# A change to a kernel

A Trainium2 kernel in Tile for eight cores. Each change is traced through the code before it is run; then its result is given, and at the end why.

## The inputs

From the reference program:

~~~python
D_MODEL = 1024
BATCH = 1
SEQ = 2048
DEPTH = 1
N_ATTN_HEADS = 4
ATTN_HEAD_DIM = 64
ATTN_V_DIM = 2 * ATTN_HEAD_DIM
ATTN_WIDTH = N_ATTN_HEADS * ATTN_V_DIM
LRU_WIDTH = D_MODEL - ATTN_WIDTH
LRU_BLOCKS = 8
LRU_BLOCK_DIM = LRU_WIDTH // LRU_BLOCKS
LRU_CONV_WIDTH = 4
LRU_CONV_LEFT = 2
LRU_C = 8.0
N_DIRECTIONS = 2
IN_WIDTH = 3 * ATTN_WIDTH + 2 * LRU_WIDTH
D_FF = 2816
FFN_CONV_WIDTH = 3
FFN_CONV_LEFT = (FFN_CONV_WIDTH - 1) // 2
Q_BLOCK = 128
NORM_EPS = 1e-6
kernel_name = "hymba_diffattn_rglru_convglu_encoder"
_drawn_inputs = setup_float32
def setup_float32(seed: int = 0) -> dict:
    key = jax.random.key(0)
    ks = jax.random.split(key, 24)
    f32 = jnp.float32
    def nrm(k, shape, scale):
        return jax.random.normal(k, shape, f32) * scale
    a0 = jax.random.uniform(ks[12], (DEPTH, N_DIRECTIONS, LRU_WIDTH), f32, 0.9, 0.999)
    s0 = a0 ** (1.0 / LRU_C)
    lru_lambda = jnp.log(s0) - jnp.log1p(-s0)
    return {
        "x": jax.random.normal(ks[0], (BATCH, SEQ, D_MODEL), f32),
        "attn_norm_g": 1.0 + nrm(ks[1], (DEPTH, D_MODEL), 0.02),
        "w_in": nrm(ks[2], (DEPTH, D_MODEL, IN_WIDTH), D_MODEL ** -0.5),
        "lambda_q1": nrm(ks[3], (DEPTH, ATTN_HEAD_DIM), 0.1),
        "lambda_k1": nrm(ks[4], (DEPTH, ATTN_HEAD_DIM), 0.1),
        "lambda_q2": nrm(ks[5], (DEPTH, ATTN_HEAD_DIM), 0.1),
        "lambda_k2": nrm(ks[6], (DEPTH, ATTN_HEAD_DIM), 0.1),
        "subln_g": 1.0 + nrm(ks[7], (DEPTH, ATTN_V_DIM), 0.02),
        "lru_conv_w": nrm(ks[8], (DEPTH, LRU_CONV_WIDTH, LRU_WIDTH), LRU_CONV_WIDTH ** -0.5),
        "lru_conv_b": nrm(ks[9], (DEPTH, LRU_WIDTH), 0.02),
        "lru_w_a": nrm(ks[10], (DEPTH, N_DIRECTIONS, LRU_BLOCKS, LRU_BLOCK_DIM, LRU_BLOCK_DIM), LRU_BLOCK_DIM ** -0.5),
        "lru_b_a": nrm(ks[11], (DEPTH, N_DIRECTIONS, LRU_WIDTH), 0.1),
        "lru_w_x": nrm(ks[13], (DEPTH, N_DIRECTIONS, LRU_BLOCKS, LRU_BLOCK_DIM, LRU_BLOCK_DIM), LRU_BLOCK_DIM ** -0.5),
        "lru_b_x": nrm(ks[14], (DEPTH, N_DIRECTIONS, LRU_WIDTH), 0.1),
        "lru_lambda": lru_lambda,
        "w_out": nrm(ks[15], (DEPTH, D_MODEL, D_MODEL), D_MODEL ** -0.5),
        "ffn_norm_g": 1.0 + nrm(ks[16], (DEPTH, D_MODEL), 0.02),
        "w_up": nrm(ks[17], (DEPTH, D_MODEL, 2 * D_FF), D_MODEL ** -0.5),
        "ffn_conv_w": nrm(ks[18], (DEPTH, FFN_CONV_WIDTH, 2 * D_FF), FFN_CONV_WIDTH ** -0.5),
        "ffn_conv_b": nrm(ks[19], (DEPTH, 2 * D_FF), 0.02),
        "w_down": nrm(ks[20], (DEPTH, D_FF, D_MODEL), D_FF ** -0.5),
        "final_norm_g": 1.0 + nrm(ks[21], (D_MODEL,), 0.02),
    }
def setup_float32(seed=0):
    import zlib
    import numpy as np
    out = dict(_drawn_inputs(seed))
    spreads = {}
    factors = {'lambda_q1': 3.932,
     'lambda_k1': 2.854,
     'lambda_q2': 8.0,
     'subln_g': 5.196,
     'lru_b_a': 5.804,
     'lru_b_x': 4.545,
     'ffn_norm_g': 4.282,
     'ffn_conv_b': 4.373,
     'final_norm_g': 2.746}
    for name, (base, spread) in spreads.items():
        noise = np.random.default_rng([zlib.crc32(name.encode()), seed]).standard_normal(out[name].shape)
        drawn = base * np.exp(spread * noise) if base else spread * noise
        out[name] = __import__('jax').numpy.asarray(drawn.astype(out[name].dtype))
    for name, factor in factors.items():
        out[name] = (out[name] * factor).astype(out[name].dtype)
    return out
def setup_inputs():
    return {k: jnp.asarray(v).astype(jnp.bfloat16) for k, v in setup_float32(0).items()}
~~~

## The kernel

This version passes the check below.

~~~python
import numpy as np
import ml_dtypes
import concourse.bass as bass
import concourse.tile as tile
from concourse.kernels.custom_comms.operand import get_peer_info
from concourse.libnrt import ArmIdentity
from concourse import mybir
BF = mybir.dt.bfloat16
F32 = mybir.dt.float32
AF = mybir.ActivationFunctionType
ALU = mybir.AluOpType
AX = mybir.AxisListType
GROUPS = [list(range(8))]
EPS = 1e-6
D = 1024
S = 2048
DFF = 2816
KB = 1024
def input_shard_spec():
    ch = ("core_a", "core_b", "hbm")
    return {
        "x": (None, ch, None),
        "lru_conv_w": (None, None, ch),
        "lru_conv_b": (None, ch),
        "lru_w_a": (None, None, ch, None, None),
        "lru_b_a": (None, None, ch),
        "lru_w_x": (None, None, ch, None, None),
        "lru_b_x": (None, None, ch),
        "lru_lambda": (None, None, ch),
    }
def _tables():
    bf = ml_dtypes.bfloat16
    t = np.arange(S)
    hi, lo = (t // 128) * 128.0, (t % 128) * 1.0
    one, zero = np.ones(S), np.zeros(S)
    aug = np.zeros((8, 3, 5, S), np.float32)
    corr = np.zeros((8, 128, 128), np.float32)
    sc = np.zeros((8, 4), np.float32)
    j = np.arange(128)[:, None]
    i = np.arange(128)[None, :]
    for r in range(8):
        c = 8.0 * 2.0 ** (-2 * (r // 2 + 1))
        aug[r, 0] = np.stack([-c * hi, -c * lo, one, one, zero])
        aug[r, 1] = -aug[r, 0]
        aug[r, 1, 2:4] = -1.0
        aug[r, 2] = np.stack([one, one, c * hi, c * lo, one])
        corr[r] = -2.0 * c * np.maximum(j - i, 0)
        sc[r] = [1.0 - r % 2, -(r % 2), 0.0 if r == 0 else 1.0, 0.0 if r == 7 else 1.0]
    return aug.astype(bf), corr.astype(bf), sc
def kernel(tc, ins, outs):
    nc = tc.nc
    with tc.tile_pool(name="sb", bufs=1) as sb, tc.tile_pool(
        name="ps", bufs=1, space=bass.MemoryType.PSUM
    ) as ps:
        ET = mybir.EngineType
        with tc.manual_schedule(engines={ET.PE, ET.Activation, ET.DVE, ET.Pool, ET.SP}):
            _body(tc, nc, ins, outs, sb, ps)
def _body(tc, nc, ins, outs, sb, ps):
    pe, act, dve, pool, sp = nc.tensor, nc.scalar, nc.vector, nc.gpsimd, nc.sync
    cnt = [0]
    def T(shape, dt, off, name):
        cnt[0] += 1
        n = f"{name}_{cnt[0]}"
        return sb.tile(shape, dt, offset=off, name=n, tag=n)
    def P(shape, bank, name, dt=F32):
        cnt[0] += 1
        n = f"{name}_{cnt[0]}"
        return ps.tile(shape, dt, offset=bank * 2048, name=n, tag=n)
    cur = [0]
    def C(shape, dt, name):
        size = int(np.prod(shape[1:])) * (2 if dt == BF else 4)
        size = (size + 31) // 32 * 32
        t = T(shape, dt, cur[0], name)
        cur[0] += size
        return t
    pid = nc.partition_id()
    aug_np, corr_np, sc_np = _tables()
    id_d = nc.inline_tensor(np.eye(128).astype(ml_dtypes.bfloat16), name="id_tab")
    aug_d = nc.inline_tensor(aug_np, name="aug_tab")
    sc_d = nc.inline_tensor(sc_np, name="sc_tab")
    ct_d = nc.inline_tensor(corr_np, name="corr_tab")
    rowmax_d = nc.dram_tensor("rowmax", [16, 128], BF)
    halo_d = nc.dram_tensor("halo_rows", [8, 2, D], BF)
    ident_t = C([128, 128], BF, "ident")
    corr_t = C([128, 128], BF, "corr")
    ident, corr = ident_t[:], corr_t[:]
    ident2t = C([128, 64], BF, "ident2t")
    eps = C([128, 2], F32, "eps")
    sct = C([128, 4], F32, "sct")
    gatt = C([128, 8], BF, "gatt")
    gatt32 = C([128, 8], F32, "gatt32")
    gffn = C([128, 8], BF, "gffn")
    gffn32 = C([128, 8], F32, "gffn32")
    gsub = C([128, 1], BF, "gsub")
    gsub32 = C([128, 1], F32, "gsub32")
    gfin = C([128, D], BF, "gfin")
    cwr = C([44, 4, 128], BF, "cwr")
    cw32 = C([128, 4, 44], F32, "cw32")
    lpar = C([128, 8], BF, "lpar")
    lpar32 = C([128, 8], F32, "lpar32")
    kk = C([128, 6], F32, "kk")
    wga = C([128, 2, 64], BF, "wga")
    wgx = C([128, 2, 64], BF, "wgx")
    dg = C([128, 4, 128], BF, "dg")
    lq = C([128, 4, 64], BF, "lq")
    lp = C([128, 2, 64], F32, "lp")
    ls = C([128, 4], F32, "ls")
    fac = C([128, 1], F32, "fac")
    ssq = C([128, 4], F32, "ssq")
    mhalf = C([128, 4], F32, "mhalf")
    half = C([128, 1], F32, "half")
    rs = C([128, 16], F32, "rs")
    rso = C([128, 8], F32, "rso")
    fss = C([128, 8], F32, "fss")
    ones2 = C([128, 2], BF, "ones2")
    nmx = C([128, 2], BF, "nmx")
    gd = C([1, 4], F32, "gd")
    flag = C([1, 1], mybir.dt.int32, "flag")
    mxb = C([128, 16], F32, "mxb")
    nmax = C([128, 16], BF, "nmax")
    nmaxT = C([16, 128], BF, "nmaxT")
    hcol = C([128, 8, 2], BF, "hcol")
    O_WOUT = 9 * KB
    assert cur[0] <= O_WOUT, cur[0]
    O_WUP = O_WOUT + 16 * KB
    O_WDN = O_WUP + 88 * KB
    O_R = O_WDN + 44 * KB
    cur[0] = O_R
    rQ = C([128, 8, 512], BF, "rQ")
    QR = C([128, 8, 256], BF, "QR")
    V = C([128, 16, 129], BF, "V")
    O_PT = cur[0]
    cur[0] += 6 * KB
    oS = [C([128, 8, 128], BF, "oS") for _ in range(2)]
    O_CS = cur[0]
    cS = [C([128, 8, 128], BF, "cS") for _ in range(2)]
    yr = C([128, 4, 256], BF, "yr")
    O_YSD = cur[0]
    ysd = C([64, 8, 256], BF, "ysd")
    xm = C([128, 2, D], BF, "xm")
    O_X2 = cur[0]
    x2 = C([128, 2, D], F32, "x2")
    O_TMP = cur[0]
    rG = T([64, 8, 256], BF, O_X2, "rG")
    win = T([128, 8, 2560], BF, O_WUP, "win")
    o = O_WUP + 44 * KB
    hT = T([128, 8, 256], BF, o, "hT")
    xs = T([128, 2, D], BF, o + 4 * KB, "xs")
    junk = T([128, 2, D], BF, o + 8 * KB, "junk")
    sV = T([128, 8, 2, 129], BF, o + 12 * KB, "sV")
    o = O_WUP + 66 * KB
    sX = T([64, 8, 256], BF, o, "sX")
    sG = T([64, 8, 256], BF, o + 4 * KB, "sG")
    sQ = T([64, 8, 512], BF, o + 8 * KB, "sQ")
    x = ins["x"]
    w_in = ins["w_in"]
    act.dma_start(out=lpar[:, 7:8], in_=ins["lru_lambda"].rearrange("o d c -> (d c) o"))
    act.dma_start(out=ident, in_=id_d[:, :])
    for t in range(2):
        sp.dma_start(out=xm[:, t, :], in_=x[0, t * 128 : (t + 1) * 128, :])
    sp.dma_start(out=gatt[:], in_=ins["attn_norm_g"][0, :].rearrange("(k p) -> p k", p=128))
    def load_win(c0, n):
        sp.dma_start(
            out=win[:, :, c0 : c0 + n], in_=w_in[0, :, c0 : c0 + n].rearrange("(k p) c -> p k c", p=128)
        )
    for c0 in (1536, 1792, 2048, 2304):
        load_win(c0, 256)
    for c0 in (0, 512):
        load_win(c0, 256)
    for i, nm in enumerate(("lambda_q1", "lambda_k1", "lambda_q2", "lambda_k2")):
        sp.dma_start(out=lq[:, i, :], in_=ins[nm][:, :].to_broadcast([128, 64]))
    pool.dma_start(out=lpar[0:64, 0:4], in_=ins["lru_conv_w"][0].rearrange("t c -> c t"))
    for d in range(2):
        pool.dma_start(out=lpar[64 * d : 64 * d + 64, 4:5], in_=ins["lru_conv_b"].rearrange("o c -> c o"))
    pool.dma_start(out=lpar[:, 5:6], in_=ins["lru_b_a"].rearrange("o d c -> (d c) o"))
    pool.dma_start(out=lpar[:, 6:7], in_=ins["lru_b_x"].rearrange("o d c -> (d c) o"))
    pool.dma_start(out=wga[0:64], in_=ins["lru_w_a"][0, :, 0].rearrange("d i j -> i d j"))
    pool.dma_start(out=wgx[0:64], in_=ins["lru_w_x"][0, :, 0].rearrange("d i j -> i d j"))
    warm = T([128, 512], BF, O_PT, "warm")
    dve.memset(warm[:], 0.0)
    dve.memset(eps[:, 0:1], EPS)
    dve.memset(mhalf[:], -0.5)
    dve.memset(half[:], 0.5)
    xr = T([128, S + 4], BF, O_WDN, "xr")
    dve.memset(xr[64:128, :], 0.0)
    dve.memset(ones2[:], 0.0)
    dve.memset(ones2[0:64, 0:1], 1.0)
    dve.memset(ones2[64:128, 1:2], 1.0)
    pw = P([128, 512], 7, "pwarm")
    def warmup(n):
        for _ in range(n):
            pe.matmul(pw[:], warm[:, 0:128], warm[:], start=True, stop=True)
    warmup(16)
    def rstd(ap, eps=EPS):
        if eps:
            pool.tensor_scalar(ap, ap, eps, None, ALU.add)
        pool.tensor_tensor(ap, ap, mhalf[:, 0 : ap.shape[1]], ALU.pow)
    act.activation(junk[:, 0, :], xm[:, 0, :], AF.Square, scale=D**-0.5, accum_out=ssq[:, 0:1])
    dve.tensor_tensor_reduce(
        junk[:, 1, :], xm[:, 1, :], xm[:, 1, :], 1.0 / D, EPS, ALU.mult, ALU.add, ssq[:, 1:2]
    )
    dve.tensor_copy(gatt32[:], gatt[:])
    dve.tensor_copy(kk[:, 0:1], lpar[:, 7:8])
    act.activation(kk[:, 1:2], kk[:, 0:1], AF.Abs)
    act.activation(kk[:, 1:2], kk[:, 1:2], AF.Exp, scale=-1.0)
    act.activation(kk[:, 1:2], kk[:, 1:2], AF.Ln, bias=1.0)
    rstd(ssq[:, 0:1])
    rstd(ssq[:, 1:2], 0.0)
    for t in range(2):
        dve.tensor_scalar(xs[:, t, :], xm[:, t, :], ssq[:, t : t + 1], None, ALU.mult)
    for t in range(2):
        tp = [P([128, 4, 128], 2 * t + e, "tp", BF) for e in range(2)]
        for e in range(2):
            for k in range(4):
                pe.transpose(tp[e][:, k, :], xs[:, t, (4 * e + k) * 128 : (4 * e + k + 1) * 128], ident)
        for k in range(4):
            for e in range(2):
                dst, g = hT[:, 4 * e + k, t * 128 : (t + 1) * 128], gatt32[:, 4 * e + k : 4 * e + k + 1]
                if e:
                    act.activation(dst, tp[e][:, k, :], AF.Copy, scale=g)
                else:
                    dve.tensor_scalar(dst, tp[e][:, k, :], g, None, ALU.mult)
    warmup(6)
    for t_ in (wga, wgx, dg):
        dve.memset(t_[64:128], 0.0)
    dve.memset(xr[0:64, 0:2], 0.0)
    dve.memset(xr[0:64, S + 2 : S + 4], 0.0)
    dve.memset(sV[:, :, :, 128:129], 1.0)
    dve.tensor_scalar(kk[:, 2:3], kk[:, 0:1], -1.0, 0.0, ALU.mult, ALU.max)
    dve.tensor_tensor(kk[:, 3:4], kk[:, 1:2], kk[:, 2:3], ALU.add)
    dve.tensor_scalar(kk[:, 4:5], kk[:, 3:4], -4.0, None, ALU.mult)
    dve.tensor_scalar(kk[:, 5:6], kk[:, 3:4], 4.0, None, ALU.mult)
    kneg, kpos = kk[:, 4:5], kk[:, 5:6]
    nbk = [0]
    def proj(c0, name):
        nbk[0] += 1
        pg = P([128, 256], 4 + nbk[0] % 4, name)
        for k in range(8):
            pe.matmul(pg[:], win[:, k, c0 : c0 + 128], hT[:, k, :], start=k == 0, stop=k == 7)
        return pg
    def proj_qk(m):
        pg = proj(128 * m, "pq")
        for e in range(2):
            dve.tensor_copy(sQ[:, 2 * m + e, 0:256], pg[64 * e : 64 * e + 64, :])
        pg = proj(512 + 128 * m, "pk")
        for e in range(2):
            act.copy(sQ[:, 2 * m + e, 256:512], pg[64 * e : 64 * e + 64, :])
    def proj_v(t):
        nbk[0] += 1
        pv = P([128, 4, 128], 6 + t, "pv")
        for k in range(8):
            pe.matmul(
                pv[:], hT[:, k, t * 128 : (t + 1) * 128], win[:, k, 1024:1536], start=k == 0, stop=k == 7
            )
        for c in range(2):
            dve.tensor_copy(sV[:, c::2, t, 0:128], pv[:])
    def alltoall(dst, src, pattern="R p S c -> S p R c", **kw):
        with tc.collective(replica_groups=GROUPS, shared_outs=[dst], sems=1) as cc:
            (recv,) = cc.sems
            cc.remote_dma_broadcast_einops(dst, src, remote_sem=recv, rearrange=pattern, **kw)
            cc.wait_inc(recv, 16, acquire=[dst])
    xcb = T([128, S], BF, O_WDN + 5 * KB, "xcb")
    th_r = T([128, S], F32, O_WDN + 9 * KB, "th_r")
    th_i = T([128, S], BF, O_WDN + 17 * KB, "th_i")
    aa = T([128, S], F32, O_WDN + 21 * KB, "aa")
    tau = T([128, S], BF, O_WDN + 29 * KB, "tau")
    uu = T([128, S], BF, O_WDN + 33 * KB, "uu")
    hh = T([128, S], BF, O_WDN + 9 * KB, "hh")
    def conv(c):
        px = P([128, 512], c, "px")
        for t in range(4):
            pe.matmul(px[:], dg[:, t, :], xr[:, c * 512 + t : c * 512 + t + 512], start=t == 0, stop=t == 3)
        dve.tensor_scalar(xcb[:, c * 512 : c * 512 + 512], px[:], lpar32[:, 4:5], None, ALU.add)
    def gates(c):
        cs = slice(c * 512, (c + 1) * 512)
        for w, i, dst in ((wga, 5, th_r), (wgx, 6, th_i)):
            pr = P([128, 512], i - 3, "pr")
            pe.matmul(pr[:], w[:].rearrange("i d j -> i (d j)"), xcb[:, cs], start=True, stop=True)
            act.activation(dst[:, cs], pr[:], AF.Tanh, bias=lpar32[:, i : i + 1], scale=0.5)
        act.activation(aa[:, cs], th_r[:, cs], AF.Exp, bias=kneg, scale=kneg)
        act.activation(tau[:, cs], th_r[:, cs], AF.Tanh, bias=kpos, scale=kpos)
        dve.scalar_tensor_tensor(th_i[:, cs], th_i[:, cs], 1.0, xcb[:, cs], ALU.add, ALU.mult)
        dve.scalar_tensor_tensor(uu[:, cs], aa[:, cs], 0.25, aa[:, cs], ALU.mult, ALU.mult)
        dve.scalar_tensor_tensor(tau[:, cs], uu[:, cs], 0.25, tau[:, cs], ALU.add, ALU.mult)
    def lru_sqrt(c):
        cs = slice(c * 512, (c + 1) * 512)
        act.activation(tau[:, cs], tau[:, cs], AF.Sqrt)
    def lru_u(c):
        cs = slice(c * 512, (c + 1) * 512)
        dve.tensor_tensor(uu[:, cs], tau[:, cs], th_i[:, cs], ALU.mult)
    for m in range(4):
        pg = proj(1536 + 128 * m, "pxr")
        dve.tensor_copy(sX[:, 2 * m, :], pg[0:64, :])
        act.copy(sX[:, 2 * m + 1, :], pg[64:128, :])
    alltoall(xr[0:64, 2 : S + 2].rearrange("p (R c) -> p R c", R=8), sX[:])
    for c0 in (256, 768):
        pool.tensor_copy(win[0:1, 0, c0 : c0 + 1], xr[0:1, 2:3])
        load_win(c0, 256)
    for m in range(4):
        pg = proj(2048 + 128 * m, "pgr")
        for e in range(2):
            act.activation(sG[:, 2 * m + e, :], pg[64 * e : 64 * e + 64, :], AF.Gelu_apprx_tanh)
        if m == 1:
            dve.tensor_copy(lpar32[:, 4:8], lpar[:, 4:8])
            dve.tensor_copy(lpar32[0:64, 0:4], lpar[0:64, 0:4])
            dve.tensor_scalar(lpar32[:, 5:7], lpar32[:, 5:7], 0.5, None, ALU.mult)
            for h in range(2):
                hs = slice(64 * h, 64 * h + 64)
                dve.tensor_copy(ident2t[hs, :], ident[hs, hs])
                for t in range(4):
                    dve.tensor_scalar(
                        dg[0:64, t, hs], ident[0:64, 0:64], lpar32[0:64, t : t + 1], None, ALU.mult
                    )
    alltoall(rG[:], sG[:])
    for c0 in (1024, 1280):
        pool.tensor_copy(win[0:1, 0, c0 : c0 + 1], rG[0:1, 0, 0:1])
        load_win(c0, 256)
    pool.memset(rQ[64:128], 0.0)
    pool.memset(QR[64:128], 0.0)
    pool.dma_start(out=corr, in_=ct_d[bass.ds(pid, 1), :, :].rearrange("o p f -> p (o f)"))
    pool.dma_start(out=sct[:], in_=sc_d[bass.ds(pid, 1), :].to_broadcast([128, 4]))
    for t_, i in ((rQ[64:69, :, 0:256], 0), (QR[64:69, :, :], 1), (rQ[64:69, :, 256:512], 2)):
        pool.dma_start(
            out=t_, in_=aug_d[bass.ds(pid, 1), i, :, :].rearrange("o r (R t) -> (o r) R t", R=8)
        )
    conv(0)
    conv(1)
    proj_qk(0)
    gates(0)
    conv(2)
    conv(3)
    proj_qk(1)
    gates(1)
    proj_qk(2)
    gates(2)
    proj_qk(3)
    alltoall(rQ[0:64], sQ[:])
    gates(3)
    dve.tensor_tensor(lp[:], lq[:, 0:4:2, :], lq[:, 1:4:2, :], ALU.mult)
    dve.tensor_reduce(ls[:, 0:2], lp[:], AX.X, ALU.add)
    act.activation(ls[:, 2:4], ls[:, 0:2], AF.Exp)
    for c in range(4):
        lru_sqrt(c)
    proj_v(0)
    dve.tensor_copy(QR[0:64, :, :], rQ[0:64, :, 0:256])
    proj_v(1)
    alltoall(V[:].rearrange("p (R t) c -> p R (t c)", R=8), sV[:].rearrange("p S t c -> p S (t c)"))
    sq = T([128, 4, 512], BF, O_CS, "sq")
    for h in range(2):
        qk = rQ[0:64, 4 * h : 4 * h + 4, :]
        dve.tensor_tensor(sq[64 * h : 64 * h + 64], qk, qk, ALU.mult)
    for c in range(4):
        lru_u(c)
    dve.tensor_tensor(ls[:, 0:1], ls[:, 2:3], ls[:, 3:4], ALU.subtract)
    dve.tensor_scalar(ls[:, 1:2], ls[:, 0:1], 0.2, None, ALU.add)
    dve.scalar_tensor_tensor(fac[:], ls[:, 1:2], sct[:, 1:2], sct[:, 0:1], ALU.mult, ALU.add)
    sp.dma_start(out=gffn[:], in_=ins["ffn_norm_g"][0, :].rearrange("(k p) -> p k", p=128))
    sp.dma_start(out=gsub[:], in_=ins["subln_g"].rearrange("o p -> p o"))
    for t in range(3):
        sp.dma_start(out=cwr[:, t, :], in_=ins["ffn_conv_w"][0, t, :].rearrange("(k p) -> k p", p=128))
    sp.dma_start(out=cwr[:, 3, :], in_=ins["ffn_conv_b"][0, :].rearrange("(k p) -> k p", p=128))
    sp.dma_start(out=gfin[:], in_=ins["final_norm_g"].rearrange("(o n) -> o n", o=1).to_broadcast([128, D]))
    wout = T([128, 8, D], BF, O_WOUT, "wout")
    w_out = ins["w_out"]
    pool.tensor_copy(wout[0:1, 0, 0:1], V[0:1, 0, 0:1])
    for f in range(4):
        sp.dma_start(out=wout[:, f, :], in_=w_out[0, 128 * f : 128 * f + 128, :])
    for r in range(8):
        sp.dma_start(
            out=wout[16 * r : 16 * r + 16, 4:8, :],
            in_=w_out[0, 512 + 64 * r : 576 + 64 * r, :].rearrange("(f p) n -> p f n", p=16),
        )
    wup = [T([128, 2, 2 * DFF], BF, O_WUP + 22 * KB * q, "wup") for q in range(4)]
    wdn = [T([128, D], BF, O_WDN + 2 * KB * f, "wdn") for f in range(22)]
    def load_wup(i, after):
        k, h = i // 2, i % 2
        dst = wup[k // 2][:, k % 2, h * DFF : (h + 1) * DFF]
        pool.tensor_copy(dst[0:1, 0:1], after)
        sp.dma_start(out=dst, in_=ins["w_up"][0, k * 128 : k * 128 + 128, h * DFF : (h + 1) * DFF])
    def load_wdn(f, after):
        dst = wdn[f][:]
        pool.tensor_copy(dst[0:1, 0:1], after)
        sp.dma_start(out=dst, in_=ins["w_down"][0, f * 128 : f * 128 + 128, :])
    steps = [(par, hf, jp) for par in range(2) for hf in range(2) for jp in range(8)]
    pts, pos = {}, {}
    def scores(g, again=False, slot=None):
        par, hf, jp = steps[g]
        blocks = [par + 2 * (4 * hf + b) for b in range(4)]
        ts = slice(par * 128, par * 128 + 128)
        qv = [rQ[:, 4 * hf : 4 * hf + 4, ts], QR[:, 4 * hf : 4 * hf + 4, ts]]
        s = P([128, 2, 512], 4 * (1 - g % 2), "s")
        for jj in range(2):
            j = 2 * jp + jj
            kt = rQ[:, jp, 256 + jj * 128 : 384 + jj * 128]
            nr = sum(1 for b in blocks if b < j)
            dia = j in blocks
            if nr:
                pe.matmul(
                    s[:, jj, 0 : nr * 128], kt, qv[1][:, 0:nr, :], start=True, stop=True, skip_group_check=True
                )
            if nr < 4:
                pe.matmul(
                    s[:, jj, nr * 128 : 512], kt, qv[0][:, nr:4, :], start=True, stop=not dia,
                    skip_group_check=True,
                )
            if dia:
                pe.matmul(
                    s[:, jj, nr * 128 : nr * 128 + 128], ident, corr, start=False, stop=True,
                    skip_group_check=True,
                )
        pt = pts[g] if again else T([128, 2, 512], BF, O_PT + 2 * KB * (g % 3 if slot is None else slot), "pt")
        act.activation(pt[:], s[:], AF.Exp, scale=0.125)
        pts[g] = pt
    def pv(g):
        par, hf, jp = steps[g]
        if jp == 0 and g // 8 not in pos:
            pos[g // 8] = [P([128, 2, 129], 6 + b, "po") for b in range(2)]
        po = pos[g // 8]
        for b2 in range(2):
            for jj in range(2):
                j = 2 * jp + jj
                for e in range(2):
                    b = 2 * b2 + e
                    pe.matmul(
                        po[b2][:, e, :], pts[g][:, jj, b * 128 : (b + 1) * 128], V[:, j, :],
                        start=j == 0 and e == 0, stop=j == 15, skip_group_check=True,
                    )
        if jp == 7:
            g0 = (g // 8) * 4
            for b in range(2):
                r2 = rs[:, g0 + 2 * b : g0 + 2 * b + 2]
                dve.reciprocal(r2, po[b][:, :, 128:129])
                dve.tensor_scalar(r2, r2, fac[:, 0:1], None, ALU.mult)
                for e in range(2):
                    c = 2 * b + e
                    dve.tensor_scalar(
                        oS[par][:, 4 * hf + c, :], po[b][:, e, 0:128], rs[:, g0 + c : g0 + c + 1], None, ALU.mult
                    )
    def attn(g0, g1, fill):
        for g in range(g0, g1):
            if g + 1 < 32:
                scores(g + 1)
            if g == 0:
                norms()
            if g % 2 == 0:
                load_wup(g // 2, pts[g][0:1, 0, 0:1])
            pv(g)
            for fn in fill.get(g, ()):
                fn()
    def lru_scan():
        dve.tensor_tensor_scan(hh[0:64, :], aa[0:64, :], uu[0:64, :], 0.0, ALU.mult, ALU.add)
        dve.tensor_tensor_scan(
            hh[64:128, ::-1], aa[64:128, ::-1], uu[64:128, ::-1], 0.0, ALU.mult, ALU.add
        )
    def lru_out(c):
        py = P([64, 2, 256], 2 + c % 2, "py")
        pe.matmul(py[:], ident2t[:], hh[:, c * 512 : (c + 1) * 512], start=True, stop=True)
        dve.tensor_tensor(
            ysd[:, 2 * c : 2 * c + 2, :], py[:], rG[:, 2 * c : 2 * c + 2, :], ALU.mult
        )
    def lru_send():
        alltoall(yr[:], ysd[:], "R (f p) S c -> S (R p) f c", sizes=dict(f=4))
    hf1 = T([128, 8, 128], BF, O_TMP, "hf1")
    hf2 = T([128, 8, 134], BF, O_YSD, "hf2")
    class Mix:
        def __init__(self, t):
            ob = O_WDN + 22 * KB + 7 * KB * t
            self.t = t
            self.od = T([128, 4, 128], BF, ob, "od")
            self.osq = T([128, 4, 128], BF, ob + KB, "osq")
            self.onT = T([128, 4, 128], BF, ob + 2 * KB, "onT")
            self.hs = T([128, D], BF, ob + 3 * KB, "hs")
            self.xq = T([128, D], BF, ob + 5 * KB, "xq")
        def a(self):
            t, od = self.t, self.od
            dve.tensor_tensor(od[:], cS[t][:, 0:8:2, :], cS[t][:, 1:8:2, :], ALU.add)
            self.ro = rso[:, 4 * t : 4 * t + 4]
            for h in range(4):
                if t == 0:
                    dve.tensor_tensor_reduce(
                        self.osq[:, h, :], od[:, h, :], od[:, h, :], 1.0 / 128, EPS, ALU.mult, ALU.add,
                        self.ro[:, h : h + 1],
                    )
                else:
                    act.activation(
                        self.osq[:, h, :], od[:, h, :], AF.Square, scale=128**-0.5, accum_out=self.ro[:, h : h + 1]
                    )
            rstd(self.ro, EPS * t)
        def b(self):
            od = self.od
            for h in range(4):
                dve.tensor_scalar(od[:, h, :], od[:, h, :], self.ro[:, h : h + 1], None, ALU.mult)
        def b2(self):
            od = self.od
            tq = P([128, 4, 128], 2, "tq", BF)
            for h in range(4):
                pe.transpose(tq[:, h, :], od[:, h, :], ident)
            if self.t == 0:
                dve.tensor_scalar(self.onT[:], tq[:], gsub32[:, 0:1], None, ALU.mult)
            else:
                act.activation(self.onT[:], tq[:], AF.Copy, scale=gsub32[:, 0:1])
        def c(self, i):
            t = self.t
            if i == 0:
                self.px2 = [P([128, 512], 2 + h, "px2") for h in range(2)]
            ts = slice(t * 128, (t + 1) * 128)
            h = i // 2
            for f in range(4 * (i % 2), 4 * (i % 2) + 4):
                lhs = yr[:, f, ts] if f < 4 else self.onT[:, f - 4, :]
                pe.matmul(
                    self.px2[h][:], lhs, wout[:, (f + 4) % 8, h * 512 : (h + 1) * 512], start=f == 0, stop=f == 7
                )
            if i % 2:
                hsl = slice(h * 512, (h + 1) * 512)
                dve.tensor_tensor(x2[:, t, hsl], self.px2[h][:], xm[:, t, hsl], ALU.add)
        def d(self):
            t = self.t
            self.ss = fss[:, t : t + 1]
            if t == 0:
                dve.tensor_tensor_reduce(
                    self.xq[:], x2[:, t, :], x2[:, t, :], 1.0 / D, EPS, ALU.mult, ALU.add, self.ss
                )
            else:
                act.activation(self.xq[:], x2[:, t, :], AF.Square, scale=D**-0.5, accum_out=self.ss)
            rstd(self.ss, EPS * t)
        def e(self):
            t, hs = self.t, self.hs
            if t == 0:
                dve.tensor_scalar(hs[:], x2[:, t, :], self.ss, None, ALU.mult)
            else:
                act.activation(hs[:], x2[:, t, :], AF.Copy, scale=self.ss)
        def f(self):
            tp = P([128, 8, 128], 2, "tpn", BF)
            for k in range(8):
                pe.transpose(tp[:, k, :], self.hs[:, k * 128 : (k + 1) * 128], ident)
            for k in range(8):
                g = gffn32[:, k : k + 1]
                if self.t == 0:
                    dve.tensor_scalar(hf1[:, k, :], tp[:, k, :], g, None, ALU.mult)
                elif k % 2:
                    dve.tensor_scalar(hf2[:, k, 5:133], tp[:, k, :], g, None, ALU.mult)
                else:
                    act.activation(hf2[:, k, 5:133], tp[:, k, :], AF.Copy, scale=g)
    def ffn_params():
        pc = P([128, 4, 44], 3, "pc", BF)
        for i in range(4):
            pe.transpose(pc[:, i, :], cwr[:, i, :], ident[0:44, 0:44])
        dve.tensor_copy(cw32[:], pc[:])
        dve.tensor_copy(gffn32[:], gffn[:])
        dve.tensor_scalar(gsub32[:], gsub[:], 0.8, None, ALU.mult)
    def norms():
        pn = P([128, 16, 2], 2, "pn")
        for i in range(16):
            blk = sq[:, i // 4, (i % 4) * 128 : (i % 4) * 128 + 128]
            pe.matmul(pn[:, i, :], blk, ones2[:], start=True, stop=True, skip_group_check=True)
        pv4 = pn[:].rearrange("p (R s t) h -> p s R t h", s=2, t=2)
        for i in range(2):
            dve.tensor_reduce(nmx[:, i : i + 1], pv4[:, i], AX.XYZ, ALU.max)
    def bound():
        pm = P([1, 2, 128], 3, "pm")
        for i in range(2):
            pe.matmul(pm[:, i, :], nmx[:, i : i + 1], ident, start=True, stop=True, skip_group_check=True)
        dve.tensor_reduce(gd[:, 0:2], pm[:], AX.X, ALU.max)
        dve.tensor_tensor(gd[:, 2:3], gd[:, 0:1], gd[:, 1:2], ALU.mult)
        dve.tensor_scalar(flag[:], gd[:, 2:3], (60.0 * 8.0) ** 2, None, ALU.is_gt)
    def guard(g1):
        unsafe = nc.values_load(flag[:], min_val=0, max_val=1)
        with tc.If(unsafe > 0):
            for B in range(16):
                R, ts = B // 2, slice((B % 2) * 128, (B % 2) * 128 + 128)
                pr = P([128, 4, 512], 0, "prow")
                for b in range(4):
                    n = min(max(B + 1 - 4 * b, 0), 4)
                    for q, j0, j1 in ((rQ, 4 * b, 4 * b + n), (QR, 4 * b + n, 4 * b + 4)):
                        if j1 > j0:
                            spans = []
                            while j0 < j1:
                                e = j0 + 1 if j0 % 2 or j1 - j0 == 1 else j1 - (j1 - j0) % 2
                                spans.append((j0, e))
                                j0 = e
                            for k0, k1 in spans:
                                kt = (
                                    rQ[:, k0 // 2 : k1 // 2, 256:512]
                                    if k1 - k0 > 1
                                    else rQ[:, k0 // 2, 256 + (k0 % 2) * 128 : 384 + (k0 % 2) * 128]
                                )
                                dia = k0 <= B < k1
                                pe.matmul(
                                    pr[:, b, (k0 - 4 * b) * 128 : (k1 - 4 * b) * 128], q[:, R, ts], kt,
                                    start=True, stop=not dia, skip_group_check=True,
                                )
                                if dia:
                                    o = (B - 4 * b) * 128
                                    pe.matmul(
                                        pr[:, b, o : o + 128], corr, ident, start=False, stop=True,
                                        skip_group_check=True,
                                    )
                dve.tensor_reduce(mxb[:, B : B + 1], pr[:], AX.XY, ALU.max)
            dve.tensor_scalar(nmax[:], mxb[:], -1.0, None, ALU.mult)
            pT = P([16, 128], 0, "pT", BF)
            pe.transpose(pT[:], nmax[:], ident)
            dve.tensor_copy(nmaxT[:], pT[:])
            pool.dma_start(out=rowmax_d[:, :], in_=nmaxT[:])
            for row in (rQ[68:69, :, 0:256], QR[68:69, :, :]):
                pool.dma_start(out=row, in_=rowmax_d[:, :].rearrange("(o R a) q -> o R (a q)", o=1, a=2))
            for g in range(g1):
                scores(g, slot=(g1 + 1 + g % 2) % 3)
                pv(g)
            scores(g1, again=True)
    scores(0)
    fill = {0: [bound], 1: [lambda: guard(2), lru_scan], 11: [lambda: lru_out(0), lambda: lru_out(1)], 12: [lambda: lru_out(2), lambda: lru_out(3)],
            13: [lru_send], 14: [ffn_params]}
    attn(0, 16, fill)
    alltoall(cS[0][:], oS[0][:])
    m0, m1 = Mix(0), Mix(1)
    attn(16, 32, {18: [m0.a], 19: [m0.b], 20: [m0.b2], 22: [lambda: m0.c(0)], 23: [lambda: m0.c(1)], 24: [lambda: m0.c(2)],
                  25: [lambda: m0.c(3)], 26: [m0.d], 28: [m0.e], 29: [m0.f]})
    alltoall(cS[1][:], oS[1][:])
    gt1 = T([128, 22, 128], BF, O_R, "gt1")
    gt2 = T([128, 22, 132], BF, O_R + 6 * KB, "gt2")
    nfb = [0]
    def up(hsrc, n, gt, g0, fill):
        m = n - 2
        prev = None
        def finish(f, ac, gl):
            act.activation(gl[:, 0:m], ac[:, 0, 0:m], AF.Gelu_apprx_tanh)
            pool.tensor_tensor(gt[:, f, g0 : g0 + m], gl[:, 0:m], ac[:, 1, 0:m], ALU.mult)
        for f in range(22):
            nfb[0] += 1
            i = nfb[0]
            pu = P([128, 2, n], (0, 1, 4, 5)[i % 4], "pu")
            ac = T([128, 2, 132], F32, O_R + 12 * KB + 1056 * (i % 6), "ac")
            gl = T([128, 132], BF, O_R + 12 * KB + 6336 + 288 * (i % 6), "gl")
            fis = (f, f + 22)
            for half, fi in enumerate(fis):
                for k in range(8):
                    pe.matmul(
                        pu[:, half, :], wup[k // 2][:, k % 2, fi * 128 : (fi + 1) * 128], hsrc[:, k, :],
                        start=k == 0, stop=k == 7,
                    )
            for half, fi in enumerate(fis):
                act.activation(
                    ac[:, half, 0:m], pu[:, half, 1 : m + 1], AF.Identity,
                    bias=cw32[:, 3, fi : fi + 1], scale=cw32[:, 1, fi : fi + 1],
                )
            for tap in (0, 2):
                for half, fi in enumerate(fis):
                    dve.scalar_tensor_tensor(
                        ac[:, half, 0:m], pu[:, half, tap : tap + m], cw32[:, tap, fi : fi + 1], ac[:, half, 0:m],
                        ALU.mult, ALU.add,
                    )
            if prev:
                finish(*prev)
            prev = (f, ac, gl)
            for fn in fill.get(f, ()):
                fn()
        finish(*prev)
    def halo():
        with tc.collective(replica_groups=GROUPS, shared_outs=[halo_d[:, :, :]], sems=2) as cc:
            for i, src in enumerate((m0.hs[0:1, :], m1.hs[127:128, :])):
                cc.remote_dma_broadcast_einops(
                    halo_d[:, i, :], src, remote_sem=cc.sems[i], repeat="R p c -> S (R p) c"
                )
                cc.wait_inc(cc.sems[i], 16, acquire=[halo_d[:, i, :]])
        with nc.allow_non_contiguous_dma(reason="halo"):
            for i, off in ((0, 7), (1, 1)):
                sp.dma_start(
                    out=hcol[:, :, i],
                    in_=halo_d[bass.ds((pid + off) % 8, 1), 1 - i, :].rearrange("o (k p) -> p (o k)", p=128),
                )
    def halo_in():
        for i, col in ((0, 0), (1, 133)):
            dve.scalar_tensor_tensor(
                hf2[:, :, col], hcol[:, :, i], sct[:, 2 + i : 3 + i], gffn32[:], ALU.mult, ALU.mult
            )
        dve.tensor_copy(hf2[:, :, 1:3], hf1[:, :, 0:2])
        dve.tensor_copy(hf2[:, :, 3:5], hf1[:, :, 126:128])
    def wd(f0, f1):
        def run():
            for f in range(f0, f1):
                load_wdn(f, hf2[0:1, 0, 133:134] if f >= 11 else cS[1][0:1, 0, 0:1])
        return run
    up(hf1, 128, gt1, 1, {2: [m1.a], 4: [m1.b], 6: [m1.b2, wd(0, 3)], 7: [lambda: m1.c(0), wd(3, 6)], 8: [lambda: m1.c(1)],
                          9: [lambda: m1.c(2)], 10: [lambda: m1.c(3)], 11: [m1.d, wd(6, 11)], 13: [m1.e, halo], 15: [m1.f],
                          20: [halo_in, wd(11, 22)]})
    up(hf2, 134, gt2, 0, {})
    pool.tensor_copy(gt1[:, :, 0:128:127], gt2[:, :, 0:4:3])
    by_logical = {}
    for k in range(128):
        a = ArmIdentity(k, n=128)
        by_logical[a.logical] = a.pa
    def route(logical):
        info = get_peer_info(by_logical[logical], by_logical[logical - logical % 8])
        return info.peer_pid, info.peer_routing_id, info.peer_dma_mask
    ev = [T([128, 8, D], BF, O_WUP + 20 * KB + 16 * KB * t, "ev") for t in range(2)]
    with tc.collective(replica_groups=GROUPS, shared_outs=[ev[0][:], ev[1][:]], sems=2) as cc:
        cc.wait_entry_barrier(synchronizes=[])
        for t in (1, 0):
            gsrc = gt2[:, :, 4:132] if t else gt1
            pd = [P([128, 512], (6 if t else 2) + h, "pd") for h in range(2)]
            xo = T([128, D], F32, O_WUP + 4 * KB * t, "xo")
            jk = T([128, D], BF, O_WUP + 8 * KB + 2 * KB * t, "jk")
            fin = T([128, D], BF, O_WUP + 12 * KB + 2 * KB * t, "fin")
            xg = T([128, D], F32, O_WUP + 52 * KB + 4 * KB * t, "xg")
            fs = fss[:, 2 + 3 * t : 5 + 3 * t]
            for h in range(2):
                hsl = slice(h * 512, (h + 1) * 512)
                for f in range(22):
                    pe.matmul(
                        pd[h][:], gsrc[:, f, :], wdn[f][:, hsl], start=f == 0, stop=f == 21
                    )
                dve.tensor_tensor(xo[:, hsl], pd[h][:], x2[:, t, hsl], ALU.add)
                act.activation(jk[:, hsl], xo[:, hsl], AF.Square, scale=D**-0.5, accum_out=fs[:, h : h + 1])
                if h == 0:
                    pool.tensor_scalar(fs[:, 2:3], fs[:, 0:1], EPS, None, ALU.add)
                dve.tensor_tensor(xg[:, hsl], xo[:, hsl], gfin[:, hsl], ALU.mult)
            pool.tensor_tensor(fs[:, 2:3], fs[:, 2:3], fs[:, 1:2], ALU.add)
            rstd(fs[:, 2:3], 0.0)
            act.activation(fin[:, 512:D], xg[:, 512:D], AF.Copy, scale=fs[:, 2:3])
            dve.tensor_scalar(fin[:, 0:512], xg[:, 0:512], fs[:, 2:3], None, ALU.mult)
            rows = outs[0][0].rearrange("(r t p) n -> t p r n", r=8, t=2)[t]
            for arm in tc.SwitchCoreId([mybir.EngineType.Pool, mybir.EngineType.SP], n=128):
                r = arm.logical % 8
                if r:
                    to, chip, mask = route(arm.logical)
                    cc.remote_dma(
                        ev[t][:, r, :], fin[:], remote_sem=cc.sems[t], pid=to, routing_id=chip, dma_engine_mask=mask
                    )
                else:
                    sp.dma_start(out=rows[:, 0, :], in_=fin[:])
                    got = sum(route(arm.logical + q)[2].bit_count() for q in range(1, 8))
                    cc.wait_inc(cc.sems[t], got, acquire=[ev[t][:, 1:8, :]])
                    sp.dma_start(out=rows[:, 1:8, :], in_=ev[t][:, 1:8, :])
~~~

## The check

Each version is built for the chip and then run in the instruction-level simulator with its race detector on. The run must end, and the outputs must be finite and agree with the reference within bounds. A version can fail by a data race, a semaphore race, a deadlock, NaN or inf, wrong values, a read of memory that it has not written, or a refusal by the build. The simulator fills memory that was never written with NaN and refuses most reads of bytes that still belong to an earlier tile. Tile gives a tile its slot at its first write; tiles of one tag take their slots in the order in which the code first writes them, while other ready work may be reordered; a deadlock over slots is found when the kernel is built.

## Change 1, to the kernel above

~~~diff
--- before.py
+++ after.py
@@ -137,6 +137,7 @@
     yr = C([128, 4, 256], BF, "yr")
     O_YSD = cur[0]
     ysd = C([64, 8, 256], BF, "ysd")
+    cur[0] += 64
     xm = C([128, 2, D], BF, "xm")
     O_X2 = cur[0]
     x2 = C([128, 2, D], F32, "x2")
@@ -460,8 +461,7 @@
         )
     def lru_send():
         alltoall(yr[:], ysd[:], "R (f p) S c -> S (R p) f c", sizes=dict(f=4))
-    hf1 = T([128, 8, 128], BF, O_TMP, "hf1")
-    hf2 = T([128, 8, 134], BF, O_YSD, "hf2")
+    hfm = T([128, 8, 258], BF, O_YSD, "hfm")
     class Mix:
         def __init__(self, t):
             ob = O_WDN + 22 * KB + 7 * KB * t
@@ -530,17 +530,18 @@
             else:
                 act.activation(hs[:], x2[:, t, :], AF.Copy, scale=self.ss)
         def f(self):
-            tp = P([128, 8, 128], 2, "tpn", BF)
-            for k in range(8):
-                pe.transpose(tp[:, k, :], self.hs[:, k * 128 : (k + 1) * 128], ident)
-            for k in range(8):
-                g = gffn32[:, k : k + 1]
-                if self.t == 0:
-                    dve.tensor_scalar(hf1[:, k, :], tp[:, k, :], g, None, ALU.mult)
-                elif k % 2:
-                    dve.tensor_scalar(hf2[:, k, 5:133], tp[:, k, :], g, None, ALU.mult)
-                else:
-                    act.activation(hf2[:, k, 5:133], tp[:, k, :], AF.Copy, scale=g)
+            tp = [P([128, 4, 128], 2 + e, "tpn", BF) for e in range(2)]
+            for e in range(2):
+                for k in range(4):
+                    c = (4 * e + k) * 128
+                    pe.transpose(tp[e][:, k, :], self.hs[:, c : c + 128], ident)
+            for k in range(4):
+                for e in range(2):
+                    g, dst = gffn32[:, 4 * e + k : 4 * e + k + 1], hfm[:, 4 * e + k, 128 * self.t + 1 : 128 * self.t + 129]
+                    if self.t and e:
+                        act.activation(dst, tp[e][:, k, :], AF.Copy, scale=g)
+                    else:
+                        dve.tensor_scalar(dst, tp[e][:, k, :], g, None, ALU.mult)
     def ffn_params():
         pc = P([128, 4, 44], 3, "pc", BF)
         for i in range(4):
@@ -616,37 +617,45 @@
     attn(16, 32, {18: [m0.a], 19: [m0.b], 20: [m0.b2], 22: [lambda: m0.c(0)], 23: [lambda: m0.c(1)], 24: [lambda: m0.c(2)],
                   25: [lambda: m0.c(3)], 26: [m0.d], 28: [m0.e], 29: [m0.f]})
     alltoall(cS[1][:], oS[1][:])
-    gt1 = T([128, 22, 128], BF, O_R, "gt1")
-    gt2 = T([128, 22, 132], BF, O_R + 6 * KB, "gt2")
+    NE = 14
+    gt = T([128, 22, 256], BF, O_R, "gt")
+    hf2 = T([128, 8, 134], BF, O_R + 43 * KB // 2, "hf2")
     nfb = [0]
-    def up(hsrc, n, gt, g0, fill):
+    def up(f0, f1, src, dsts, fill):
+        n = src.shape[2]
         m = n - 2
+        wide = n > 256
         prev = None
         def finish(f, ac, gl):
             act.activation(gl[:, 0:m], ac[:, 0, 0:m], AF.Gelu_apprx_tanh)
-            pool.tensor_tensor(gt[:, f, g0 : g0 + m], gl[:, 0:m], ac[:, 1, 0:m], ALU.mult)
-        for f in range(22):
+            for (a, b), o in dsts:
+                pool.tensor_tensor(gt[:, f, o : o + b - a], gl[:, a:b], ac[:, 1, a:b], ALU.mult)
+        for f in range(f0, f1):
             nfb[0] += 1
-            i = nfb[0]
-            pu = P([128, 2, n], (0, 1, 4, 5)[i % 4], "pu")
-            ac = T([128, 2, 132], F32, O_R + 12 * KB + 1056 * (i % 6), "ac")
-            gl = T([128, 132], BF, O_R + 12 * KB + 6336 + 288 * (i % 6), "gl")
+            i = nfb[0] % 4
+            if wide:
+                pu = [P([128, n], (0, 4, 6, 2)[i] + h, "pu") for h in range(2)]
+            else:
+                pb = P([128, 2, n], (0, 1, 4, 5)[i], "pu")
+                pu = [pb[:, h, :] for h in range(2)]
+            ac = T([128, 2, 256], F32, O_R + 11 * KB + 2560 * i, "ac")
+            gl = T([128, 256], BF, O_R + 13 * KB + 2560 * i, "gl")
             fis = (f, f + 22)
             for half, fi in enumerate(fis):
                 for k in range(8):
                     pe.matmul(
-                        pu[:, half, :], wup[k // 2][:, k % 2, fi * 128 : (fi + 1) * 128], hsrc[:, k, :],
+                        pu[half][:, 0:n], wup[k // 2][:, k % 2, fi * 128 : (fi + 1) * 128], src[:, k, :],
                         start=k == 0, stop=k == 7,
                     )
             for half, fi in enumerate(fis):
                 act.activation(
-                    ac[:, half, 0:m], pu[:, half, 1 : m + 1], AF.Identity,
+                    ac[:, half, 0:m], pu[half][:, 1 : m + 1], AF.Identity,
                     bias=cw32[:, 3, fi : fi + 1], scale=cw32[:, 1, fi : fi + 1],
                 )
             for tap in (0, 2):
                 for half, fi in enumerate(fis):
                     dve.scalar_tensor_tensor(
-                        ac[:, half, 0:m], pu[:, half, tap : tap + m], cw32[:, tap, fi : fi + 1], ac[:, half, 0:m],
+                        ac[:, half, 0:m], pu[half][:, tap : tap + m], cw32[:, tap, fi : fi + 1], ac[:, half, 0:m],
                         ALU.mult, ALU.add,
                     )
             if prev:
@@ -669,22 +678,23 @@
                     in_=halo_d[bass.ds((pid + off) % 8, 1), 1 - i, :].rearrange("o (k p) -> p (o k)", p=128),
                 )
     def halo_in():
-        for i, col in ((0, 0), (1, 133)):
+        for i, col in ((0, 0), (1, 257)):
             dve.scalar_tensor_tensor(
-                hf2[:, :, col], hcol[:, :, i], sct[:, 2 + i : 3 + i], gffn32[:], ALU.mult, ALU.mult
+                hfm[:, :, col], hcol[:, :, i], sct[:, 2 + i : 3 + i], gffn32[:], ALU.mult, ALU.mult
             )
-        dve.tensor_copy(hf2[:, :, 1:3], hf1[:, :, 0:2])
-        dve.tensor_copy(hf2[:, :, 3:5], hf1[:, :, 126:128])
     def wd(f0, f1):
         def run():
             for f in range(f0, f1):
-                load_wdn(f, hf2[0:1, 0, 133:134] if f >= 11 else cS[1][0:1, 0, 0:1])
+                load_wdn(f, hfm[0:1, 0, 257:258] if f >= 11 else cS[1][0:1, 0, 0:1])
         return run
-    up(hf1, 128, gt1, 1, {2: [m1.a], 4: [m1.b], 6: [m1.b2, wd(0, 3)], 7: [lambda: m1.c(0), wd(3, 6)], 8: [lambda: m1.c(1)],
-                          9: [lambda: m1.c(2)], 10: [lambda: m1.c(3)], 11: [m1.d, wd(6, 11)], 13: [m1.e, halo], 15: [m1.f],
-                          20: [halo_in, wd(11, 22)]})
-    up(hf2, 134, gt2, 0, {})
-    pool.tensor_copy(gt1[:, :, 0:128:127], gt2[:, :, 0:4:3])
+    up(0, NE, hfm[:, :, 1:129], [((0, 126), 1)],
+       {2: [m1.a, lambda: m1.c(0)], 3: [lambda: m1.c(2)], 4: [m1.b], 6: [wd(0, 3)], 7: [m1.b2, wd(3, 6)],
+        9: [lambda: m1.c(1), lambda: m1.c(3)], 10: [m1.d, wd(6, 11)], 12: [m1.e, halo], 13: [m1.f]})
+    halo_in()
+    up(NE, 22, hfm, [((0, 256), 0)], {NE: [wd(11, 22)]})
+    pool.tensor_copy(hf2[:, :, 0:3], hfm[:, :, 0:3])
+    pool.tensor_copy(hf2[:, :, 3:134], hfm[:, :, 127:258])
+    up(0, NE, hf2, [((3, 132), 127), ((0, 1), 0)], {})
     by_logical = {}
     for k in range(128):
         a = ArmIdentity(k, n=128)
@@ -696,7 +706,7 @@
     with tc.collective(replica_groups=GROUPS, shared_outs=[ev[0][:], ev[1][:]], sems=2) as cc:
         cc.wait_entry_barrier(synchronizes=[])
         for t in (1, 0):
-            gsrc = gt2[:, :, 4:132] if t else gt1
+            gsrc = gt[:, :, 128 * t : 128 * t + 128]
             pd = [P([128, 512], (6 if t else 2) + h, "pd") for h in range(2)]
             xo = T([128, D], F32, O_WUP + 4 * KB * t, "xo")
             jk = T([128, D], BF, O_WUP + 8 * KB + 2 * KB * t, "jk")
~~~

### Trace

1. The hunks, in order.
 - A 64-byte pad is added after `ysd`, so `xm`, `x2`, `rG` and `O_TMP` move up by 64.
 - `hf1` and `hf2` become `hfm`, [128, 8, 258] BF at `O_YSD`.
 - `Mix.f` uses two PSUM tiles in banks 2 and 3 and writes `hfm`.
 - `gt` replaces `gt1` and `gt2` at `O_R`. `hf2` moves to `O_R + 43 * KB // 2`.
 - `up` takes a range, a source and destinations. Its wide form uses bank pairs, and `ac`/`gl` get four slots.
 - `halo_in` and `wd` use `hfm`, column 257.
 - The fill table is rewritten: `m1.c(0)` and `m1.c(2)` go to f=2 and f=3, `m1.b2` to f=7, `m1.c(1)` and `m1.c(3)` to f=9. Three `up` calls follow, and two Pool copies build `hf2`.
 - `gsrc` is a slice of `gt`.

2. Space. `O_WUP` = 25600, `O_WDN` = 115712 and `O_R` = 160768. Then `rQ` ends at 168960, `QR` at 173056, `V` at 177184, the PT area at 183328, `oS` at 187424, `cS` at 191520, `yr` at 193568 and `ysd` at 197664. With the pad, `xm` starts at 197728. `hfm` takes 8·258·2 = 4128 bytes from 193568 to 197696, which is 32 bytes below `xm`. `x2` ends at 210016, and nothing lies beyond it now that `hf1` is gone. The usable space is about 208 KiB (about 212,800), so it fits.

3. Does `hfm` collide with live data? It covers `ysd`, whose last reader is the send in `lru_send` at step 13. The first `hfm` write is `m0.f` at step 29, after that send in program order, and Tile orders an overlapping tile behind the earlier one's accessors. The old `hf2` stood on the same bytes. This closes.

4. The `O_R` area. `gt` takes 22·256·2 = 11264 bytes, exactly 11 KiB. Slot i of `ac` begins at 11 KiB + 2560·i and is 2048 bytes; `gl` follows with 512. Slot 3 ends at 11264 + 10240 = 21504. `hf2` runs from 22016 to 24160 relative to `O_R`, over the PT tail and `oS[0]` (21792 to 25888 is all of `oS` in absolute terms minus `O_R`: 183328−160768 = 22560 to 26656, corrected). `oS[0]` was sent before step 16, and `cS` begins at 26656, above `hf2`. No live tile is hit.

5. Indices of the three `up` calls. The first has n=128 and m=126; output 0 is centred on `hfm` column 2, which is token 1, and goes to `gt` columns 1 to 126. The second has n=258 and m=256, so columns 0 to 255. In the third, `hf2` holds `hfm` 0..2 and 127..257 (131 columns into 3:134). Output 3 is centred on `hf2` column 4, which is `hfm` 128, token 127; outputs 3..131 fill 127..255, and output 0 fills column 0. All 256 columns are written for f 0 to 21. The values close.

6. PSUM of the wide form. A half is 258·4 = 1032 bytes, within one 2 KiB bank. At f=14, `nfb` is 15 and i=3, giving banks 2 and 3 after `m1.f`'s `tpn` reads; then banks 0/1, 4/5, 6/7. Each earlier tile has had its last access in program order, so this closes. The narrow form keeps banks 0, 1, 4 and 5.

7. The `Mix.f` operands: two 1024-byte bf16 tiles in banks 2 and 3. The transposes write the input dtype, and VectorE and ScalarE read PSUM into SBUF bf16, which is legal. At step 29 the scores hold banks 0, 1, 4 and 5 and `po` holds 6 and 7. Free.

8. The reordered fills for `m1`, on banks 2 and 3. The lines are `self.px2 = [P([128, 512], 2 + h, "px2") for h in range(2)]`, run when i == 0, and `tq = P([128, 4, 128], 2, "tq", BF)` in `b2`. By hand:
 - f=2: `c(0)` creates `px2[0]` in bank 2 and `px2[1]` in bank 3, and runs operands 0 to 3 (`yr`) into bank 2 with `start=f == 0`.
 - f=3: `c(2)` runs operands 0 to 3 into bank 3.
 - f=7: `b2` transposes into `tq`, offset 2·2048, bank 2.
 - f=9: `c(1)` adds operands 4 to 7 into `px2[0]`, bank 2, with no start, then DVE reads it.
 Is `px2[0]` finished when `tq` is first written? It is not: four matmuls and the evacuation into `x2` come later. Before the change `b2` ran at f=6 and `c(0)` at f=7, so the two lifetimes did not overlap.

9. What the overlap does. `tq` takes its slot at its first write, the first transpose of f=7, and must wait until `px2[0]` is released. That release depends on every accessor of `px2[0]`, including the matmuls of `c(1)` and the `tensor_tensor` into `x2`. Those matmuls read `self.onT[:, f - 4, :]`, which `b2` writes from `tq`. So `tq` waits on `px2[0]`, `px2[0]` on `c(1)`, `c(1)` on `onT`, and `onT` on `tq`. The cycle follows from the slot wait and these data dependencies; TensorE program order, pinned here by `manual_schedule`, adds a second edge the same way.

10. Could the bank be shared instead? `tq` is 4·128·2 = 1024 bytes from the start of bank 2 and `px2[0]` is all 2048 bytes, so the byte ranges overlap. Were nothing to hold `tq` back, the transposes would overwrite the partial sums and, by the Trainium skill's PSUM page, a transpose of 2-byte elements clears the bank's written bits. On a chip the result would then be wrong values. The slot wait comes before that.

11. The rest. `halo_in` runs in program order after `halo` and writes `hfm` columns 0 and 257 before the wide `up` reads them. `wd(11, 22)` reads column 257 after that write. `gt` is fully written before `gsrc`. No other fault appears.

12. Weighing. The new layout and the index map hold. The rewritten fill table opens `m1`'s accumulator in bank 2 at f=2 and asks for the same bank at f=7, before the accumulator can close, and the closing needs that very tile. This holds on every schedule and is met when slots are settled, so the forecast is a deadlock; a lesser chance is that the overlap surfaces as a stale-tile access or as wrong sums.

Verdict before the run: it deadlocks (chance of passing: 4 in 100).

### Result

The version deadlocked.

~~~text
concourse.bass_interp.DeadlockException: Deadlock detected!
Tile tq_276_1753 (needed by I-1754, InstMatmult from kernel.py::497) is waiting for a slot of tag 'tq_276' (without tag= or offset=, a tile's tag is its name) of pool 'ps' (bufs=1); live tiles on the bytes of that tag's free slots: px2_259_1598.
If tiles on the same bytes must be live at the same time, give one of them other bytes, for example with offset= or a larger ring window.
Core 0, ins I-1755, InstMatmult from kernel.py::497 deadlocked waiting for instruction I-1754, InstMatmult from kernel.py::497 to start in instruction I-1755
Core 0, ins I-1756, InstMatmult from kernel.py::497 deadlocked waiting for instruction I-1755, InstMatmult from kernel.py::497 to start in instruction I-1756
Core 0, ins I-1758, InstActivation from kernel.py::501 deadlocked waiting for instruction I-1754, InstMatmult from kernel.py::497 to complete in instruction I-1758
Core 0, ins I-1758, InstActivation from kernel.py::501 deadlocked waiting for instruction I-1756, InstMatmult from kernel.py::497 to complete in instruction I-1758
Core 0, ins I-1758, InstActivation from kernel.py::501 deadlocked waiting for instruction I-1757, InstMatmult 
~~~

## Trying a fix

Steps 8 and 9 found it: `tq_276` in the message is the tile of `m1.b2`, and `px2_259` is `px2[0]`, opened in bank 2 by `m1.c(0)`. A repair must give `m1`'s `tq` other bytes; bank 6 is free between `po` and the wide `up`.

~~~diff
--- before.py
+++ after.py
@@ -493,5 +493,5 @@
         def b2(self):
             od = self.od
-            tq = P([128, 4, 128], 2, "tq", BF)
+            tq = P([128, 4, 128], 2 + 4 * self.t, "tq", BF)
             for h in range(4):
                 pe.transpose(tq[:, h, :], od[:, h, :], ident)
~~~

`m1` transposes into bank 6, so nothing waits on `px2[0]` before `onT` exists. The last `po` there is read before the first `up`, whose tiles use banks 0, 1, 4 and 5; the wide form reaches bank 6 only after f=7. `m0` keeps bank 2, since `po` is live at step 20. The space totals do not change. The remaining risk is a fault in the new halo or `gt` paths that the deadlock hid; the recount finds none. Chance of passing: 88 in 100.

The patched version passed the check.

The patched version passed the check; it was not run on a chip. It cures the fault: `m1`'s `tq` shares no bytes with its `px2`. It gives up none of the change and keeps the early `c(0)` and `c(2)`. "A repair must give `m1`'s `tq` other bytes" is too strong. The message asks this of one of the two tiles, so other banks for `m1`'s `px2`, or `b2` ahead of `c(0)`, would also part them by the code.

## Why change 1 failed

The deciding rule comes from the message: a tile gets bytes only when no live tile is on them. Tile keeps the first writes of overlapping tiles in program order, here `px2[0]` and then `tq`. With these two in that order no order of the other work could help, since the waiting tile feeds the matmuls that must close the live one. The passing kernel had `m1.b2` at f=6 and `m1.c(0)` at f=7, so the transposes into `tq` and its reader came before the accumulator opened.

On a chip. The build stops while the instructions are being ordered, so no program exists and nothing reaches a chip.

The trace in hindsight. Steps 8 and 9 decided it. The message names the two tiles and the activation that waits for the transposes into `tq`; the links from `onT` through `c(1)` to the release of `px2[0]` are read from the code. Step 4's "21792 to 25888" is false: `oS` lies at 22560 to 26656 relative to `O_R`, which the same step then gives. Step 3's "The old `hf2` stood on the same bytes" is true only in part: the old tile covered the first 2144 of `hfm`'s 4128 bytes. Recounted, the other numbers hold: `hfm` ends at 197696 under `xm` at 197728, slot 3 ends at 21504, and the third `up` covers columns 127 to 255 and column 0. The patched version passes with the layout, index map and wide banks unchanged, which settles those doubts for the simulator. Step 10's wrong sums were never reached (not run). The run showed no second fault.

To carry over. When half of an accumulation is moved earlier in a fill table, list every PSUM tile that is first written between the accumulator's first and last matmuls, and check that none lies on its bytes. A tile first written after the last matmul only waits for the accumulator's last read, which is harmless unless that read depends, in any way (by data, by a slot wait or by its engine's order, for example), on the tile or on work behind the tile's first write. Above all check the tile from which the later matmuls' own operands are made.
